# A change to a kernel

A Trainium2 kernel in raw Bass. Each change is traced through the code before it is run; then its result is given, and at the end why.

## The inputs

From the reference program:

~~~python
D_MODEL = 1024
BATCH = 1
SEQ = 256
DEPTH = 2
HEAD_DIM = 64
MEM_HEADS = 4
MEM_WIDTH = MEM_HEADS * HEAD_DIM
SB_HEADS = (D_MODEL - MEM_WIDTH) // (2 * HEAD_DIM)
MOBA_HEADS = SB_HEADS
SB_WIDTH = SB_HEADS * HEAD_DIM
MOBA_WIDTH = MOBA_HEADS * HEAD_DIM
MIX_WIDTH = SB_WIDTH + MOBA_WIDTH + MEM_WIDTH
IN_COLS = 4 * SB_WIDTH + 4 * MOBA_WIDTH + 2 * MEM_WIDTH
MEM_LEN = 256
SB_BLOCK = 128
MOBA_BLOCK = 256
MOBA_TOPK = 3
MOBA_Q_CHUNK = 64
ROPE_THETA = 500000.0
ROPE_DIMS = HEAD_DIM // 4
NORM_EPS = 1e-6
NEG_INF = -1e30
DEPTH_2 = 1
BLOCK = 128
N_META = 16
META_PAD = BLOCK - N_META
WINDOW = 128
ROPE_THETA_2 = 10000.0
RMS_EPS = 1e-6
NEG_INF_2 = -1e30
SWA_Q_HEADS = 16
SWA_KV_HEADS = 4
SWA_GROUP = SWA_Q_HEADS // SWA_KV_HEADS
SWA_WIDTH = SWA_Q_HEADS * HEAD_DIM
DIFF_HEADS = 8
DIFF_V_DIM = 2 * HEAD_DIM
DIFF_WIDTH = DIFF_HEADS * DIFF_V_DIM
D_FF = ((8 * D_MODEL // 3 + 255) // 256) * 256
QA_COLS = SWA_Q_HEADS * HEAD_DIM
KA_COLS = SWA_KV_HEADS * HEAD_DIM
def setup_inputs(seed=0):
    out = dict(first_inputs(seed))
    for name, value in second_inputs(seed + 1).items():
        if name != "x":
            out[name + "_2"] = value
    return out
def setup_inputs(seed=0):
    import zlib
    import numpy as np
    out = dict(_drawn_inputs(seed))
    spreads = {}
    factors = {'norm_g': 3.161,
     'mem_norm_g': 8.0,
     'attn_sink_2': 64.0,
     'diff_subln_gain_2': 3.383,
     'post_mix_gain_2': 3.394,
     'pre_ffn_gain_2': 3.45,
     'post_ffn_gain_2': 16.605}
    for name, (base, spread) in spreads.items():
        noise = np.random.default_rng([zlib.crc32(name.encode()), seed]).standard_normal(out[name].shape)
        drawn = base * np.exp(spread * noise) if base else spread * noise
        out[name] = __import__('jax').numpy.asarray(drawn.astype(out[name].dtype))
    for name, factor in factors.items():
        out[name] = (out[name] * factor).astype(out[name].dtype)
    return out
~~~

## The kernel

This version passes the check below. Parts that the changes do not touch are left out, as marked.

~~~python
import math
from contextlib import ExitStack
import numpy as np
import concourse.bass as bass
from concourse import mybir
F32 = mybir.dt.float32
F32R = mybir.dt.float32r
BF16 = mybir.dt.bfloat16
ACT = mybir.ActivationFunctionType
ALU = mybir.AluOpType
AX = mybir.AxisListType
P = 128
D = 1024
T = 256
NT = T // P
KC = D // P
DEPTH = 2
DH = 64
MEM_HEADS = 4
MEMW = MEM_HEADS * DH
SBW = (D - MEMW) // 2
ROPE1 = DH // 4
THETA1, THETA2 = 500000.0, 10000.0
EPS = 1e-6
NEG = -1e30
META = 16
KVH = 4
QA, KA, VA = 1024, 256, 256
QB = KB = VB = 1024
IN2 = QA + KA + VA + QB + KB + VB + 2 * D
DIFF_HEADS = 8
DFF = ((8 * D // 3 + 255) // 256) * 256
LAMBDA_INIT = 0.8 - 0.6 * math.exp(-0.3 * 0)
SCALE = DH ** -0.5
NSLOT = 5
NRAW = 4
UK = 2
NSTAGE = 3
NGAIN = 2
SMALL_BANK = 6
SMALL = 6
SPLIT_AHEAD = 3
SPLIT_LAST = ("diff", "mb", "wo", "bswa", "mkv")
C_ID, C_TRI, C_ONE = 0, 128, 256
# ... lines 45 to 48 left out
C_COSM = C_SIN2 + NT * DH
C_SINM = C_COSM + DH
C_END = C_SINM + DH
B_ID, B_SB, B_LOW, B_UP, B_END = 0, 128, 256, 384, 512
# ... lines 53 to 58 left out
    def angles(pos, theta, dims):
        inv = np.float32(theta) ** (-np.arange(dims // 2, dtype=np.float32) * np.float32(2.0)
                                    / np.float32(dims))
        a = pos.astype(np.float32)[:, None] * inv.astype(np.float32)[None, :]
        c, s = np.cos(a.astype(np.float64)), np.sin(a.astype(np.float64))
        return np.concatenate([c, c], 1), np.concatenate([-s, s], 1)
# ... lines 65 to 81 left out
KINDS = {
# ... lines 83 to 88 left out
class Plan:
    def __init__(self):
        self.groups, self.steps, self.units = [], [], []
        self.bank_user = {}
        self.count = dict.fromkeys(("attn", "evac_act", "evac_dve", "jobs", "softs", "sbs", "outs", "batches",
                                    "his", "gated", "roped", "pts", "blends", "norms", "rstd", "norm_done",
                                    "groups", "silus", "turns"), 0)
    def next(self, name, n=1):
        self.count[name] += n
        return self.count[name]
    def group(self, kind, banks, units, **kw):
        g = dict(kind=kind, banks=banks, t_done=[], free=[], **kw)
        if kind in KINDS:
            g["ga"] = self.next("attn") - 1
            g["by"] = "evac_act"
        elif kind in ("mkv", "metakv"):
# ... lines 105 to 115 left out
SLOTS = {
# ... lines 117 to 119 left out
               turn_mix=(7.5,)),
    "mem": dict(turn_qk=(1,), gate=(0.25, 2.25), scores=(1.75, 1.75, 4.25, 4.25), turn_p=(4, 5.25, 6.5, 7.5),
                out=(5.75, 6.75, 7.75, 8.75), turn_mix=(11.5,)),
    "swa": dict(turn_qk=(3.25, 2.75), scores=(4.5, 4.5, 6.5, 6.5), turn_p=(5.5, 6, 7.5, 8),
                out=(6.25, 7, 8.25, 9), turn_mix=(10.5,)),
    "diff": dict(turn_qk=(1.5, 2.5), scores=(4.25, 4.25), blend=(6.25,), turn_p=(7.75,), out=(8.75,),
                 turn_mix=(9.75,)),
}
def attention_slots(g):
    slots = {}
    jobs = [dict(g=g, a=a) for a in range(4)]
    for a in (0, 2):
        jobs[a]["mate"] = jobs[a + 1]
    for what, places in SLOTS[g["kind"]].items():
        for n, at in enumerate(places):
            if what == "turn_qk":
                s = dict(g=g, part=n)
            elif what == "gate":
                s = dict(g=g, t=n)
            elif what == "turn_mix":
                s = dict(g=g)
            else:
                s = jobs[n]
            slots.setdefault(at, []).append((what, s))
    return slots
def lay_out(timeline):
# ... lines 146 to 148 left out
    for what, arg in timeline:
        if what in ("unit", "unit_a") or (what == "unit_b" and arg["g"]["kind"] == "metakv"):
            order.append(arg)
    begun = ended = split = 0
    held = len(order)
    def splits(most=len(order)):
        nonlocal split
        while split < min(most, held) and split < begun + SPLIT_AHEAD and split < ended + NSLOT:
            steps.append(("split", order[split]))
            split += 1
# ... lines 159 to 173 left out
            if g["kind"] in ("mb", "swa", "diff") and tile == 1:
# ... lines 175 to 183 left out
    for what, arg in timeline:
# ... lines 185 to 204 left out
def number(pl, steps):
    slot_dmas = [0] * NRAW
    reader = {}
    probs_reader = {}
    outs_of_pt = []
# ... lines 210 to 219 left out
    def ring(s, free, of=""):
        n = len(ring_free)
        s[of + "bank"] = SMALL_BANK + n % 2
        s[of + "bank_free"] = ring_free[n - 2] if n >= 2 else None
        ring_free.append(free)
    for what, s in steps:
        g = s.get("g") if isinstance(s, dict) else None
        if what in ("unit", "unit_end"):
# ... lines 228 to 233 left out
                if tile or g["kind"] == "metakv":
# ... lines 235 to 293 left out
        elif what == "turn_p":
            s["batch"] = pl.next("batches") - 1
            s["pt"] = pl.next("pts") - 1
            ring(s, ("pt_ready", s["pt"] + 1))
            s["pt_free"] = outs_of_pt[s["pt"] - 2] if s["pt"] >= 2 else None
            probs_reader[s["j"] % 4] = ("tp_done", s["batch"] + 1)
            if g["kind"] in ("swa", "diff"):
                meta_turned[s["j"] % 2] = s["pt"] + 1
        elif what == "out":
            s["o"] = pl.next("outs") - 1
            ring(s, ("out_used", s["o"] + 1), "out_")
            if g["kind"] == "mem":
                last_mem = g
            s["first_out"] = "last_out" not in g
# ... lines 308 to 312 left out
        elif what in ("norm", "addnorm", "metanorm"):
# ... lines 314 to 333 left out
        if what in ("turn_norm", "turn_meta", "turn_f", "turn_mix"):
# ... lines 335 to 352 left out
def make_plan(W):
    pl = Plan()
    line = []
    def cols(w, rows, *ranges):
        return (w, rows, ranges)
    def add(gi):
        line.extend(("unit", u) for u in gi["units"])
    def units_of(loads_of, operand):
        return [((c, c + UK), loads_of(c), operand) for c in range(0, KC, UK)]
    def norm(what="norm", **kw):
        N = dict(**kw)
        return [(what, dict(norm=N, t=t)) for t in range(1 if what == "metanorm" else NT)]
    def norm_turns(source, dest, t):
        return [("turn_norm", dict(source=source, dest=dest, t=t, c=c)) for c in range(0, KC, 4)]
    def tile_by_tile(units, between=()):
        line.extend(("unit_a", u) for u in units)
        line.extend(between)
        line.extend(("unit_b", u) for u in units)
    w1 = [W["w_in"][layer] for layer in range(DEPTH)]
    pairs = 0
    def banks():
        nonlocal pairs
        pairs += 1
        return (0, 1) if pairs % 2 else (2, 3)
    def memory_norm():
        return (norm(source="mem", dest="mem_n"),
                [turn for t in range(NT) for turn in norm_turns("mem_n", "m", t)])
    def memory_keys(layer, extra):
        g = pl.group("mkv", banks(), units_of(
            lambda c: [(0, 1, W["w_mem_kv"][layer], c, 0, 0, 2 * MEMW)], "m"), layer=layer)
        side(g, extra)
        return ("turn_mk", dict(mkv=g))
    def side(gi, extra):
        for n, u in enumerate(gi["units"]):
            line.append(("unit", u))
            line.extend(extra.get(n, []))
    def head_group(layer, kind, p):
        base = {"sb": 0, "mb": 4 * SBW, "mem": 8 * SBW}[kind]
        if kind == "mem":
            def loads(c):
                return [(0, 1, w1[layer], c, base, 0, 512)]
            mix = [("mix", 6), ("mix", 7)]
        else:
            def loads(c):
                return [(0, 4, w1[layer], c, base + p * P, SBW, P)]
            mix = [("mix", {"sb": 0, "mb": 3}[kind] + p)]
        return pl.group(kind, banks(), units_of(loads, "h"), layer=layer, pair=p, mix=mix)
    def meta_group(n):
        c0 = ([QA] + [QA + KA + VA + QB + k * 512 for k in range(4)])[n]
        return pl.group("metakv", (n % 4,), units_of(lambda c: [(0, 1, W["w_in_2"], c, c0, 0, 512)],
                                                     "m"), n=n)
# ... lines 404 to 434 left out
        outs = [pl.group("wo", banks(), units_of(
            lambda c, n=n: [(0, 1, W["w_out"][layer], c, n * 512, 0, 512)], "mix"),
            layer=layer, n=n) for n in range(2)]
# ... lines 438 to 461 left out
    for kv in range(KVH):
        def loads(c, kv=kv):
            return [(0, 1, w2, c, kv * 256, 0, 256), (256, 2, w2, c, QA + kv * DH, KA, DH)]
# ... lines 465 to 467 left out
        def loads(c, d=d):
            return [(0, 3, w2, c, QA + KA + VA + d * P, QB, P)]
# ... lines 470 to 496 left out
        def loads(c, j=j):
            return [(0, 2, W["w_ffn_in_2"], c, j * 256, DFF, 256)]
        fin.append((j, units_of(loads, "h")))
    fo = [pl.group("fout", (n, 2 + n), [], n=n) for n in range(2)]
    def outs_of(j):
        return [dict(loads=[(0, 1, W["w_ffn_out_2"], 2 * j, n * 512, 0, 512)],
                     operand="f", chunks=(2 * j, 2 * j + UK), g=fo[n],
                     first=(j == 0), last=(j == nf - 1)) for n in range(2)]
# ... lines 505 to 529 left out
    pl.steps = lay_out(line)
    number(pl, pl.steps)
    return pl
def build(nc, A, out):
    W = dict(w_in=[A["w_in"][i] for i in range(DEPTH)], w_mem_kv=[A["w_mem_kv"][i] for i in range(DEPTH)],
# ... lines 535 to 537 left out
    pl = make_plan(W)
    U, STEPS = pl.units, pl.steps
# ... lines 540 to 543 left out
    with ctx:
        def sb(name, shape, dt=F32):
            return ctx.enter_context(nc.sbuf_tensor(name, shape, dt))
        def sem(name):
            return ctx.enter_context(nc.semaphore(name))
        psum = ctx.enter_context(nc.psum_tensor("psum", [P, 8, 512], F32))
# ... lines 550 to 557 left out
        S_hi = {"h": sb("h_hi", [P, KC, T], F32R), "m": sb("m_hi", [P, KC, T], F32R),
                "mix": sb("mix_hi", [P, KC, T], F32R)}
        S_lo = {"h": sb("h_lo", [P, KC, T], F32R), "m": sb("m_lo", [P, KC, T], F32R),
                "mix": sb("mix_lo", [P, KC, T], F32R)}
        S_hi["f"], S_lo["f"] = S_hi["m"], S_lo["m"]
        gain = sb("gain", [P, NGAIN, D])
        stage = sb("stage", [P, NSTAGE, NT, 512])
# ... lines 565 to 569 left out
        probs = sb("probs", [P, 4, NT, 272])
        p_t = sb("p_t", [P, 2, 512])
        p_tm = sb("p_tm", [P, 2, NT * P])
# ... lines 573 to 575 left out
        stats = sb("stats", [P, 4, 8])
        rec = sb("rec", [P, 4, 4])
        nstat = sb("nstat", [P, 32])
        sinks = sb("sinks", [P, 32])
# ... lines 580 to 585 left out
        gflat = gates[:].rearrange("p t d -> p (t d)")
# ... lines 587 to 590 left out
        META_VA, META_KB, META_VB, META_K2 = KA, KA + VA, KA + VA + KB, KA + VA + KB + VB
        memory_turned = max(s["batch"] for what, s in STEPS if what == "turn_norm" and s["source"] == "mem_n") + 1
        meta_kv = gflat[0:META, 0:META_K2 + 2 * KA]
        SRC = {"x": x, "xn": xn, "mem": mem_v, "mem_n": mem_n}
# ... lines 595 to 606 left out
        unit_used = sem("unit_used")
# ... lines 608 to 613 left out
        turned = sem("turned")
        pt_ready = sem("pt_ready")
        turned_hi = sem("turned_hi")
        tp_done = sem("tp_done")
        scores_done = sem("scores_done")
        negmax = sem("negmax")
        probs_ready = sem("probs_ready")
# ... lines 621 to 624 left out
        out_done = sem("out_done")
        out_used = sem("out_used")
# ... lines 627 to 629 left out
        silu_ready = sem("silu_ready")
        meta_roped = max(s["roped"] for what, s in STEPS if what == "rope_meta")
        gates_ready = sem("gates_ready")
        meta_padded = sem("meta_padded")
        warm_zero = sem("warm_zero")
        lam_sums = sem("lam_sums")
        lam_exp = sem("lam_exp")
# ... lines 637 to 642 left out
        SEM = dict(s_x0=s_x[0], s_x1=s_x[1], s_small=s_small, s_meta=s_meta,
                   group_done=group_done, unit_used=unit_used,
                   evac_act=evac_act, evac_dve=evac_dve, norm_done=norm_done, tp_done=tp_done,
                   out_done=out_done, blended=blended, s_mem=s_mem, turned=turned, out_used=out_used,
                   pt_ready=pt_ready)
        def wait(eng, what):
            if what is not None:
                eng.wait_ge(SEM[what[0]], what[1])
        def rows(w, c):
            return w[c * P:(c + UK) * P, :].rearrange("(k p) n -> p k n", p=P)
# ... lines 653 to 660 left out
        for i, (what, s) in enumerate(STEPS):
# ... lines 662 to 691 left out
        def load_gain(eng, n):
            src, slot = gain_loads[n]
            if n >= NGAIN:
                eng.wait_ge(*gain_freed[n - NGAIN])
            eng.dma_start(gain[:, slot, :], src.partition_broadcast(P).rearrange("p a n -> p (a n)"))\
               .then_inc(s_gain[slot] if n else s_gain_first, 16)
        def bank_free(eng, g, t):
            prev = g["prev"][t]
            if prev is not None and prev[0]["by"]:
                eng.wait_ge(SEM[prev[0]["by"]], prev[0]["free"][prev[1]])
# ... lines 702 to 713 left out
            src = psum[:, bank, 0:n * width].rearrange("p (c w) -> p c w", c=n)
            return (S_hi[name][:, c:c + n, lo:hi], S_lo[name][:, c:c + n, lo:hi]), src
        by_ga = {g["ga"]: g for g in pl.groups if "ga" in g}
        ffn = [g for g in pl.groups if g["kind"] == "ffn"]
        ffn_turned = [s["batch"] + 1 for what, s in STEPS if what == "turn_f"]
        block = ctx.enter_context(nc.Block())
        @block.sync
# ... lines 721 to 760 left out
            def link(ins):
                order[0] += 1
                ins.then_inc(pool_order, 1)
                pool.wait_ge(pool_order, order[0])
# ... lines 765 to 843 left out
        def _(pe):
            def spin(times, n):
                for _ in range(times):
                    nc.tensor.matmul(psum[:, 5, 0:n], p_t[:, 0, 0:P], p_t[:, 0, 0:n], start=True, stop=True,
                                     skip_group_check=True)
# ... lines 849 to 851 left out
            def turn(pairs):
                for o, i, n in pairs:
                    last = nc.tensor.transpose(o, i, cf[0:n, C_ID:C_ID + n])
                last.then_inc(tp_done, 1)
            where = {}
            for i, (what, s) in enumerate(STEPS):
# ... lines 858 to 907 left out
                elif what == "turn_qk":
                    g = s["g"]
                    K = KINDS[g["kind"]]
# ... lines 911 to 933 left out
                elif what == "scores" and "mate" in s:
# ... lines 935 to 947 left out
                    def mm(o, l, r, start, stop=True):
                        return nc.tensor.matmul(o, l, r, start=start, stop=stop, skip_group_check=True)
                    idb = cb[:, B_ID:B_ID + P]
                    def query(h):
                        lo = 64 * (h["a"] % 2)
                        qoff = (h["a"] // 2) * T if kind in ("swa", "mem") else 0
                        return qk[lo:lo + 64, g["ga"] % 2, qoff:qoff + T]
                    def key(h):
                        lo = 64 * (h["a"] % 2)
                        if kind == "mem":
                            return km_t[lo:lo + 64, h["a"] // 2, :]
                        return qk[lo:lo + 64, g["ga"] % 2, koff:koff + (T + META if kind in ("swa", "diff") else T)]
                    if kind == "sb":
# ... lines 961 to 964 left out
                        for h in pair:
                            S = psum[:, 4 + h["j"] % 2]
                            mm(S[:, 0:P], idb, cb[:, B_SB:B_SB + P], False, False)
                            mm(S[:, T:T + P], idb, cb[:, B_SB:B_SB + P], False, True).then_inc(scores_done, 1)
                    elif kind == "mb":
# ... lines 970 to 973 left out
                        for h in pair:
                            S = psum[:, 4 + h["j"] % 2]
# ... lines 976 to 983 left out
                    else:
                        for t in range(NT):
                            for h in pair:
                                last = mm(psum[:, 2 + 2 * (h["j"] % 2) + t, 0:T + META],
                                          query(h)[:, t * P:(t + 1) * P], key(h), True, kind == "diff")
                                if kind == "diff" and t == NT - 1:
                                    last.then_inc(scores_done, 1)
                        if kind == "swa":
                            for h in pair:
                                for t in range(NT):
                                    m = B_LOW if t == 0 else B_UP
                                    at = P if t == 0 else 0
                                    last = mm(psum[:, 2 + 2 * (h["j"] % 2) + t, at:at + P], idb, cb[:, m:m + P],
                                              False, True)
                                last.then_inc(scores_done, 1)
                elif what == "later":
                    j = s["j"]
                    pe.wait_ge(sb_soft, s["sb"] + 1)
                    S = psum[:, 4 + j % 2]
# ... lines 1003 to 1005 left out
                    nc.tensor.matmul(S[:, P:T], cf[:, C_ONE:C_ONE + P], r[:, T:384], start=False, stop=True,
                                     skip_group_check=True).then_inc(sb_sum, 1)
                elif what == "turn_p":
                    g = s["g"]
                    kind, j, b = g["kind"], s["j"], s["batch"]
                    wait(pe, s["bank_free"])
                    if kind == "diff":
                        pe.wait_ge(blended, s["blended"])
                    else:
                        pe.wait_ge(probs_ready, j + 1)
                    pr = probs[:, j % 4]
                    blocks = [(0, 0), (1, 0), (1, 1)] if kind == "mb" else [(0, 0), (0, 1), (1, 0), (1, 1)]
                    todo = [(psum[:, s["bank"], n * P:(n + 1) * P], pr[:, t, k * P:(k + 1) * P], P)
                            for n, (t, k) in enumerate(blocks)]
                    if kind in ("swa", "diff"):
                        todo += [(psum[0:META, 2 + 2 * (j % 2) + t, 384:512], pr[:, t, T:T + META], P)
                                 for t in range(NT)]
                    turn(todo)
                elif what == "out":
                    g = s["g"]
                    kind, j, o = g["kind"], s["j"], s["o"]
                    vs = stage[:, g["ga"] % NSTAGE]
                    wide = P if kind == "diff" else DH
                    if kind == "mem":
                        vs, v0 = mkv, MEMW + s["a"] * DH
                    else:
                        v0 = KINDS[kind]["v"] + (s["a"] * DH if kind in ("sb", "mb") else 0)
                    if kind == "swa":
                        vm = gflat[:, META_VA + g["kv"] * DH:META_VA + (g["kv"] + 1) * DH]
                    elif kind == "diff":
                        vm = gflat[:, META_VB + g["d"] * P:META_VB + (g["d"] + 1) * P]
                    if kind == "sb":
                        pe.wait_ge(probs_ready, j + 1)
                        src = probs[:, j % 4].rearrange("p t k -> p (t k)")
                        blocks = [[(0, 0)], [(1, 0), (2, 1)]]
                    else:
                        pe.wait_ge(pt_ready, s["pt"] + 1)
                        src = p_t[:, s["pt"] % 2]
                        blocks = [[(0, 0)], [(1, 0), (2, 1)]] if kind == "mb" \
                            else [[(0, 0), (1, 1)], [(2, 0), (3, 1)]]
                    wait(pe, s["out_bank_free"])
                    for t in range(NT):
                        dst = psum[:, s["out_bank"], t * wide:(t + 1) * wide]
                        for n, (blk, kt) in enumerate(blocks[t]):
                            end = n == len(blocks[t]) - 1 and kind not in ("swa", "diff")
                            last = nc.tensor.matmul(dst, src[:, blk * P:(blk + 1) * P], vs[:, kt, v0:v0 + wide],
                                                    start=(n == 0), stop=end)
                        if kind in ("swa", "diff"):
                            last = nc.tensor.matmul(dst, p_tm[:, s["pt"] % 2, t * P:(t + 1) * P], vm,
                                                    start=False, stop=True)
                    last.then_inc(out_done, 1)
                elif what == "turn_mix":
                    g = s["g"]
                    b = s["batch"]
                    wait(pe, s["bank_free"])
                    pe.wait_ge(out_used, g["last_out"])
                    turn([(psum[:, s["bank"], (c * NT + t) * P:(c * NT + t + 1) * P],
                              o_st[:, g["ga"] % 2, t, c * P:(c + 1) * P], P)
                             for c in range(len(g["mix"])) for t in range(NT)])
# ... lines 1065 to 1069 left out
                elif what == "settle":
                    pe.wait_ge(probs_ready, pl.count["jobs"])
        @block.scalar
        def _(act):
            order = [0]
            def link(ins):
                order[0] += 1
                ins.then_inc(act_order, 1)
                act.wait_ge(act_order, order[0])
            def split(u):
                act.wait_ge(w_landed[u["raw"]], u["landed"])
                if u["u"] >= NSLOT:
                    act.wait_ge(unit_used, u["u"] - NSLOT + 1)
                n = u["width"]
                nc.scalar.activation(w_hi[:, u["slot"], :, 0:n], raw[:, u["raw"], :, 0:n], ACT.Copy)\
                    .then_inc(hi_ready, 1)
            nc.scalar.preload_act_table_set("natural_log_exp_and_others")
            act.wait_ge(eps_set, 1)
            for i, (what, s) in enumerate(STEPS):
                if what == "split":
# ... lines 1090 to 1113 left out
                elif what == "evac":
# ... lines 1115 to 1119 left out
                    if kind in KINDS:
                        K = KINDS[kind]
# ... lines 1122 to 1161 left out
                elif what == "scores":
# ... lines 1163 to 1165 left out
                    if kind == "sb":
                        S = psum[:, 4 + j % 2, 0:384]
# ... lines 1168 to 1172 left out
                    else:
                        act.wait_ge(negmax, s["soft"] + 1)
                        stt = stats[:, j % 4]
                        for t in range(NT):
# ... lines 1177 to 1184 left out
                        if kind == "swa":
                            last = nc.scalar.activation(stt[:, 6:8], stt[:, 4:6], ACT.Exp)
                        last.then_inc(probs_ready, 1)
                elif what == "later":
                    j = s["j"]
                    act.wait_ge(sb_sum, s["sb"] + 1)
                    pr = probs[:, j % 4].rearrange("p t k -> p (t k)")[:, 0:384]
                    nc.scalar.activation(pr, psum[:, 4 + j % 2, 0:384], ACT.Exp).then_inc(probs_ready, 1)
                elif what == "turn_p":
                    kind = s["g"]["kind"]
                    act.wait_ge(tp_done, s["batch"] + 1)
                    if s["pt"] >= 2:
                        act.wait_ge(out_done, s["pt_free"])
                    n = 384 if kind == "mb" else 512
                    last = nc.scalar.activation(p_t[:, s["pt"] % 2, 0:n], psum[:, s["bank"], 0:n], ACT.Copy)
                    if kind in ("swa", "diff"):
                        b0 = 2 + 2 * (s["j"] % 2)
                        last = nc.scalar.activation(p_tm[0:META, s["pt"] % 2, :].rearrange("p (t q) -> p t q", t=NT),
                                                    psum[0:META, b0:b0 + 2, 384:512], ACT.Copy)
                    last.then_inc(pt_ready, 1)
                elif what == "out" and s["g"]["kind"] == "diff":
                    act.wait_ge(out_done, s["o"] + 1)
                    d = s["g"]["d"]
                    c = 4 * (d % 4)
# ... lines 1209 to 1217 left out
        def _(dve):
            order = [0]
            def link(ins):
                order[0] += 1
                ins.then_inc(dve_order, 1)
                dve.wait_ge(dve_order, order[0])
            def split(u):
                dve.wait_ge(w_landed[u["raw"]], u["landed"])
                dve.wait_ge(hi_ready, u["u"] + 1)
                if u["u"] >= NSLOT:
                    dve.wait_ge(unit_used, u["u"] - NSLOT + 1)
                n = u["width"]
                nc.vector.tensor_tensor(w_lo[:, u["slot"], :, 0:n], raw[:, u["raw"], :, 0:n],
                                        w_hi[:, u["slot"], :, 0:n].bitcast(F32), ALU.subtract)\
                    .then_inc(lo_ready, 1)
            nc.vector.memset(eps_col[:], EPS).then_inc(eps_set, 1)
            nc.vector.memset(p_t[:, 0, :], 0.0).then_inc(warm_zero, 1)
            for i, (what, s) in enumerate(STEPS):
# ... lines 1236 to 1286 left out
                        nc.vector.tensor_copy(qk[:, g["ga"] % 2, 0:n0], psum[:, s["bank"], 0:n0]).then_inc(turned, 1)
                    else:
                        nc.vector.tensor_copy(qk[:, g["ga"] % 2, q_n:q_n + T + META],
                                              psum[:, s["bank"], 0:T + META]).then_inc(turned, 1)
                elif what == "turn_mk":
                    if s["mem_before"]:
                        dve.wait_ge(scores_done, s["mem_before"]["last_scores"])
                    dve.wait_ge(tp_done, s["batch"] + 1)
                    nc.vector.tensor_copy(km_t[:].rearrange("p c k -> p (c k)"), psum[:, s["bank"], :])\
                        .then_inc(turned, 1)
                elif what == "gate":
                    g, t = s["g"], s["t"]
# ... lines 1299 to 1303 left out
                    nc.vector.tensor_tensor(sgate[:, g["ga"] % 2, t, 0:gw], gt,
                                            stage[:, g["ga"] % NSTAGE, t, c0:c0 + gw],
                                            ALU.mult).then_inc(gate_done, 1)
                    dve.wait_ge(gate_done, s["n"] + 1)
                elif what == "scores":
# ... lines 1309 to 1311 left out
                    if kind == "sb":
# ... lines 1313 to 1315 left out
                        nc.vector.scalar_tensor_tensor(
                            out=sbt[:, j % 2], in0=psum[:, 4 + j % 2, 0:384], scalar=0.0,
                            in1=probs[:, j % 4].rearrange("p t k -> p (t k)")[:, 0:384],
                            op0=ALU.max, op1=ALU.add).then_inc(sb_soft, 1)
                        continue
                    dve.wait_ge(scores_done, j + 1)
                    if j >= 4:
                        dve.wait_ge(probs_ready, j - 3)
                    if kind == "mb":
                        nc.vector.tensor_reduce(stt[:, 0:1], psum[:, 4 + j % 2, 0:P], AX.X, ALU.max, negate=True)
# ... lines 1326 to 1331 left out
                    else:
                        b0 = 2 + 2 * (j % 2)
                        last = nc.vector.tensor_reduce(stt[:, 0:2], psum[:, b0:b0 + 2, 0:T + META], AX.X, ALU.max,
                                                       negate=True)
                        if kind == "swa":
                            hd = g["kv"] * 4 + s["a"]
                            link(last)
                            link(nc.vector.tensor_scalar(stt[:, 0:2], stt[:, 0:2], sinks[:, 16 + hd:17 + hd], None,
                                                         ALU.min))
                            last = nc.vector.tensor_scalar(stt[:, 4:6], stt[:, 0:2], sinks[:, hd:hd + 1], None,
                                                           ALU.add)
                    last.then_inc(negmax, 1)
                elif what == "blend":
                    j0 = s["j"]
                    j1 = j0 + 1
                    dve.wait_ge(probs_ready, j1 + 1)
                    nc.vector.reciprocal(rec[:, j0 % 4, 0:2], stats[:, j0 % 4, 2:4])
                    link(nc.vector.reciprocal(rec[:, j1 % 4, 0:2], stats[:, j1 % 4, 2:4]))
# ... lines 1350 to 1359 left out
                elif what == "out":
                    g = s["g"]
                    kind, j, o, a = g["kind"], s["j"], s["o"], s["a"]
                    st = o_st[:, g["ga"] % 2]
                    if s["first_out"] and g["ga"] >= 2:
                        dve.wait_ge(tp_done, by_ga[g["ga"] - 2]["mixed"])
                    if kind in ("mb", "mem", "swa"):
                        dve.wait_ge(probs_ready, j + 1)
                        if kind == "swa":
                            link(nc.vector.tensor_tensor(stats[:, j % 4, 2:4], stats[:, j % 4, 2:4],
                                                         stats[:, j % 4, 6:8], ALU.add))
                        link(nc.vector.reciprocal(rec[:, j % 4, 0:2], stats[:, j % 4, 2:4]))
                    dve.wait_ge(out_done, o + 1)
                    if kind == "sb":
                        last = nc.vector.tensor_tensor(
# ... lines 1375 to 1380 left out
                                out=st[:, t, a * DH:(a + 1) * DH], in0=psum[:, s["out_bank"], t * DH:(t + 1) * DH],
                                scalar=rec[:, j % 4, t:t + 1], in1=sgate[:, g["ga"] % 2, t, a * DH:(a + 1) * DH],
                                op0=ALU.mult, op1=ALU.mult)
                    elif kind == "swa":
                        for t in range(NT):
                            last = nc.vector.tensor_scalar(st[:, t, a * DH:(a + 1) * DH],
                                                           psum[:, s["out_bank"], t * DH:(t + 1) * DH],
                                                           rec[:, j % 4, t:t + 1], None, ALU.mult)
                    else:
                        d = g["d"]
                        c = 4 * (d % 4)
                        dve.wait_ge(head_rstd, d + 1)
                        for t in range(NT):
                            last = nc.vector.scalar_tensor_tensor(
                                out=st[:, t, 0:P], in0=psum[:, s["out_bank"], t * P:(t + 1) * P],
                                scalar=hstat[:, 16 + c + t:17 + c + t], in1=subln[:], op0=ALU.mult, op1=ALU.mult)
                    last.then_inc(out_used, 1)
                elif what == "evac":
                    g, t = s["g"], s["t"]
# ... lines 1400 to 1403 left out
                    if kind == "gates":
                        dve.wait_ge(*gain_use[i][1:])
                        dve.wait_ge(out_done, pl.count["outs"])
                    wait(dve, g["t_done"][t])
                    if kind == "wo":
                        xs = x[:, t, g["n"] * 512:(g["n"] + 1) * 512]
# ... lines 1410 to 1437 left out
_INS = ["x", "mem", "norm_g", "w_in", "mem_norm_g", "w_mem_kv", "w_out", "final_norm_g", "meta_tokens_2",
# ... lines 1439 to 1441 left out
def kernel(**inputs):
# ... lines 1443 to 1448 left out
    for name in _INS:
        a = _np.ascontiguousarray(inputs[name])
        arrays[f"in_{name}"] = a
        args[name] = nc.dram_tensor(f"in_{name}", a.shape, _mybir.dt.from_np(a.dtype), kind="ExternalInput").ap()
    out = nc.dram_tensor("out", (1, T, D), F32, kind="ExternalOutput").ap()
# ... lines 1454 to 1457 left out
~~~

## The check

Each version is built for the chip and then run in the instruction-level simulator with its race detector on. The run must end, and the outputs must be finite and agree with the reference within bounds. A version can fail by a data race, a semaphore race, a deadlock, NaN or inf, wrong values, a read of memory that it has not written, or a refusal by the build. The simulator fills memory that was never written with NaN and refuses most reads of bytes that still belong to an earlier tile.

## Change 1, to the kernel above

~~~diff
--- before.py
+++ after.py
@@ -92,7 +92,7 @@
         self.bank_user = {}
         self.count = dict.fromkeys(("attn", "evac_act", "evac_dve", "jobs", "softs", "sbs", "outs", "batches",
                                     "his", "gated", "roped", "pts", "blends", "norms", "rstd", "norm_done",
-                                    "groups", "silus", "turns"), 0)
+                                    "groups", "silus", "turns", "scales", "tms"), 0)
     def next(self, name, n=1):
         self.count[name] += n
         return self.count[name]
@@ -120,8 +120,8 @@
                turn_mix=(7.5,)),
     "mem": dict(turn_qk=(1,), gate=(0.25, 2.25), scores=(1.75, 1.75, 4.25, 4.25), turn_p=(4, 5.25, 6.5, 7.5),
                 out=(5.75, 6.75, 7.75, 8.75), turn_mix=(11.5,)),
-    "swa": dict(turn_qk=(3.25, 2.75), scores=(4.5, 4.5, 6.5, 6.5), turn_p=(5.5, 6, 7.5, 8),
-                out=(6.25, 7, 8.25, 9), turn_mix=(10.5,)),
+    "swa": dict(turn_qk=(3.25, 2.75), scores=(4.5, 4.5, 6.5, 6.5), scale=(6.5, 8.5), turn_p=(7, 7.25, 9, 9.25),
+                turn_tm=(7.25, 9.25), out_t=(8.25, 10.25)),
     "diff": dict(turn_qk=(1.5, 2.5), scores=(4.25, 4.25), blend=(6.25,), turn_p=(7.75,), out=(8.75,),
                  turn_mix=(9.75,)),
 }
@@ -130,6 +130,7 @@
     jobs = [dict(g=g, a=a) for a in range(4)]
     for a in (0, 2):
         jobs[a]["mate"] = jobs[a + 1]
+    pairs = [dict(g=g, c=n, heads=(jobs[2 * n], jobs[2 * n + 1])) for n in range(2)]
     for what, places in SLOTS[g["kind"]].items():
         for n, at in enumerate(places):
             if what == "turn_qk":
@@ -138,6 +139,8 @@
                 s = dict(g=g, t=n)
             elif what == "turn_mix":
                 s = dict(g=g)
+            elif what in ("scale", "turn_tm", "out_t"):
+                s = pairs[n]
             else:
                 s = jobs[n]
             slots.setdefault(at, []).append((what, s))
@@ -297,8 +300,29 @@
             ring(s, ("pt_ready", s["pt"] + 1))
             s["pt_free"] = outs_of_pt[s["pt"] - 2] if s["pt"] >= 2 else None
             probs_reader[s["j"] % 4] = ("tp_done", s["batch"] + 1)
-            if g["kind"] in ("swa", "diff"):
+            if g["kind"] == "diff":
                 meta_turned[s["j"] % 2] = s["pt"] + 1
+        elif what == "scale":
+            s["scaled"] = pl.next("scales")
+            for h in s["heads"]:
+                h["scaled"] = s["scaled"]
+        elif what == "turn_tm":
+            s["batch"] = pl.next("batches") - 1
+            s["tm"] = pl.next("tms")
+            ring(s, ("tm_ready", s["tm"]))
+            assert s["heads"][0]["pt"] % 2 == 0 and s["heads"][1]["pt"] == s["heads"][0]["pt"] + 1
+            for h in s["heads"]:
+                probs_reader[h["j"] % 4] = ("tp_done", s["batch"] + 1)
+        elif what == "out_t":
+            s["o"] = pl.next("outs") - 1
+            s["hi"] = pl.next("his")
+            s["turned"] = pl.next("turns")
+            ring(s, ("turned", s["turned"]), "out_")
+            g["last_out"] = s["o"] + 1
+            outs_of_pt.extend([s["o"] + 1] * 2)
+            name, c = g["mix"][s["c"]]
+            last = [reader[p]["u"] + 1 for p in [(name, c, t) for t in range(NT)] if p in reader]
+            s["dest_free"] = ("unit_used", max(last)) if last else None
         elif what == "out":
             s["o"] = pl.next("outs") - 1
             ring(s, ("out_used", s["o"] + 1), "out_")
@@ -630,6 +654,8 @@
         silu_ready = sem("silu_ready")
         meta_roped = max(s["roped"] for what, s in STEPS if what == "rope_meta")
         gates_ready = sem("gates_ready")
+        scaled = sem("scaled")
+        tm_ready = sem("tm_ready")
         meta_padded = sem("meta_padded")
         warm_zero = sem("warm_zero")
         lam_sums = sem("lam_sums")
@@ -644,7 +670,7 @@
                    group_done=group_done, unit_used=unit_used,
                    evac_act=evac_act, evac_dve=evac_dve, norm_done=norm_done, tp_done=tp_done,
                    out_done=out_done, blended=blended, s_mem=s_mem, turned=turned, out_used=out_used,
-                   pt_ready=pt_ready)
+                   pt_ready=pt_ready, tm_ready=tm_ready)
         def wait(eng, what):
             if what is not None:
                 eng.wait_ge(SEM[what[0]], what[1])
@@ -714,6 +740,9 @@
             src = psum[:, bank, 0:n * width].rearrange("p (c w) -> p c w", c=n)
             return (S_hi[name][:, c:c + n, lo:hi], S_lo[name][:, c:c + n, lo:hi]), src
         by_ga = {g["ga"]: g for g in pl.groups if "ga" in g}
+        def mixed_before(ga):
+            last = [g["mixed"] for g in by_ga.values() if g["ga"] < ga and g["ga"] % 2 == ga % 2 and "mixed" in g]
+            return max(last)
         ffn = [g for g in pl.groups if g["kind"] == "ffn"]
         ffn_turned = [s["batch"] + 1 for what, s in STEPS if what == "turn_f"]
         block = ctx.enter_context(nc.Block())
@@ -1011,16 +1040,42 @@
                     wait(pe, s["bank_free"])
                     if kind == "diff":
                         pe.wait_ge(blended, s["blended"])
+                    elif kind == "swa":
+                        pe.wait_ge(scaled, s["scaled"])
                     else:
                         pe.wait_ge(probs_ready, j + 1)
                     pr = probs[:, j % 4]
-                    blocks = [(0, 0), (1, 0), (1, 1)] if kind == "mb" else [(0, 0), (0, 1), (1, 0), (1, 1)]
+                    blocks = [(0, 0), (1, 0), (1, 1)] if kind == "mb" else \
+                        [(0, 0), (1, 0), (0, 1), (1, 1)] if kind == "swa" else [(0, 0), (0, 1), (1, 0), (1, 1)]
                     todo = [(psum[:, s["bank"], n * P:(n + 1) * P], pr[:, t, k * P:(k + 1) * P], P)
                             for n, (t, k) in enumerate(blocks)]
-                    if kind in ("swa", "diff"):
+                    if kind == "diff":
                         todo += [(psum[0:META, 2 + 2 * (j % 2) + t, 384:512], pr[:, t, T:T + META], P)
                                  for t in range(NT)]
                     turn(todo)
+                elif what == "turn_tm":
+                    wait(pe, s["bank_free"])
+                    pe.wait_ge(scaled, s["scaled"])
+                    turn([(psum[0:META, s["bank"], (2 * n + t) * P:(2 * n + t + 1) * P],
+                           probs[:, h["j"] % 4, t, T:T + META], P)
+                          for n, h in enumerate(s["heads"]) for t in range(NT)])
+                elif what == "out_t":
+                    g = s["g"]
+                    vs = stage[:, g["ga"] % NSTAGE]
+                    v0 = KINDS["swa"]["v"]
+                    pe.wait_ge(pt_ready, s["heads"][1]["pt"] + 1)
+                    pe.wait_ge(tm_ready, s["tm"])
+                    wait(pe, s["out_bank_free"])
+                    keys = [(vs[:, kt, v0:v0 + DH], p_t, slice(kt * T, (kt + 1) * T)) for kt in range(NT)]
+                    keys.append((gflat[:, META_VA + g["kv"] * DH:META_VA + (g["kv"] + 1) * DH], p_tm, slice(0, T)))
+                    for n, (value, prob, at) in enumerate(keys):
+                        for i, h in enumerate(s["heads"]):
+                            last = nc.tensor.matmul(psum[DH * i:DH * (i + 1), s["out_bank"], 0:T], value,
+                                                    prob[:, h["pt"] % 2, at], start=(n == 0), stop=(n == 2),
+                                                    skip_group_check=True)
+                    last.then_inc(out_done, 1)
+                    for t in range(NT):
+                        where[g["mix"][s["c"]] + (t,)] = s["turned"]
                 elif what == "out":
                     g = s["g"]
                     kind, j, o = g["kind"], s["j"], s["o"]
@@ -1030,9 +1085,7 @@
                         vs, v0 = mkv, MEMW + s["a"] * DH
                     else:
                         v0 = KINDS[kind]["v"] + (s["a"] * DH if kind in ("sb", "mb") else 0)
-                    if kind == "swa":
-                        vm = gflat[:, META_VA + g["kv"] * DH:META_VA + (g["kv"] + 1) * DH]
-                    elif kind == "diff":
+                    if kind == "diff":
                         vm = gflat[:, META_VB + g["d"] * P:META_VB + (g["d"] + 1) * P]
                     if kind == "sb":
                         pe.wait_ge(probs_ready, j + 1)
@@ -1047,10 +1100,10 @@
                     for t in range(NT):
                         dst = psum[:, s["out_bank"], t * wide:(t + 1) * wide]
                         for n, (blk, kt) in enumerate(blocks[t]):
-                            end = n == len(blocks[t]) - 1 and kind not in ("swa", "diff")
+                            end = n == len(blocks[t]) - 1 and kind != "diff"
                             last = nc.tensor.matmul(dst, src[:, blk * P:(blk + 1) * P], vs[:, kt, v0:v0 + wide],
                                                     start=(n == 0), stop=end)
-                        if kind in ("swa", "diff"):
+                        if kind == "diff":
                             last = nc.tensor.matmul(dst, p_tm[:, s["pt"] % 2, t * P:(t + 1) * P], vm,
                                                     start=False, stop=True)
                     last.then_inc(out_done, 1)
@@ -1197,11 +1250,23 @@
                         act.wait_ge(out_done, s["pt_free"])
                     n = 384 if kind == "mb" else 512
                     last = nc.scalar.activation(p_t[:, s["pt"] % 2, 0:n], psum[:, s["bank"], 0:n], ACT.Copy)
-                    if kind in ("swa", "diff"):
+                    if kind == "diff":
                         b0 = 2 + 2 * (s["j"] % 2)
                         last = nc.scalar.activation(p_tm[0:META, s["pt"] % 2, :].rearrange("p (t q) -> p t q", t=NT),
                                                     psum[0:META, b0:b0 + 2, 384:512], ACT.Copy)
                     last.then_inc(pt_ready, 1)
+                elif what == "turn_tm":
+                    act.wait_ge(tp_done, s["batch"] + 1)
+                    if s["heads"][1]["pt"] >= 2:
+                        act.wait_ge(out_done, s["heads"][1]["pt_free"])
+                    nc.scalar.activation(p_tm[0:META].rearrange("p n q -> p (n q)"), psum[0:META, s["bank"], :],
+                                         ACT.Copy).then_inc(tm_ready, 1)
+                elif what == "out_t":
+                    act.wait_ge(out_done, s["o"] + 1)
+                    wait(act, s["dest_free"])
+                    name, c = s["g"]["mix"][s["c"]]
+                    nc.scalar.activation(S_hi[name][:, c, :], psum[:, s["out_bank"], 0:T], ACT.Copy)\
+                        .then_inc(turned_hi, 1)
                 elif what == "out" and s["g"]["kind"] == "diff":
                     act.wait_ge(out_done, s["o"] + 1)
                     d = s["g"]["d"]
@@ -1318,6 +1383,23 @@
                             in1=probs[:, j % 4].rearrange("p t k -> p (t k)")[:, 0:384],
                             op0=ALU.max, op1=ALU.add).then_inc(sb_soft, 1)
                         continue
+                    if kind == "swa":
+                        if "mate" not in s:
+                            continue
+                        dve.wait_ge(scores_done, j + 2)
+                        dve.wait_ge(probs_ready, j - 2)
+                        two = stats[:, j % 4:j % 4 + 2]
+                        hd = g["kv"] * 4 + s["a"]
+                        link(nc.vector.tensor_reduce(
+                            two[:, :, 0:2],
+                            psum[:, 2:6, 0:T + META].rearrange("p (h t) k -> p h t k", h=2), AX.X, ALU.max, negate=True))
+                        link(nc.vector.tensor_tensor(
+                            two[:, :, 0:2], two[:, :, 0:2],
+                            sinks[:, 16 + hd:18 + hd].unsqueeze(2).to_broadcast([P, 2, NT]), ALU.min))
+                        nc.vector.tensor_tensor(two[:, :, 4:6], two[:, :, 0:2],
+                                                sinks[:, hd:hd + 2].unsqueeze(2).to_broadcast([P, 2, NT]),
+                                                ALU.add).then_inc(negmax, 2)
+                        continue
                     dve.wait_ge(scores_done, j + 1)
                     if j >= 4:
                         dve.wait_ge(probs_ready, j - 3)
@@ -1333,14 +1415,21 @@
                         b0 = 2 + 2 * (j % 2)
                         last = nc.vector.tensor_reduce(stt[:, 0:2], psum[:, b0:b0 + 2, 0:T + META], AX.X, ALU.max,
                                                        negate=True)
-                        if kind == "swa":
-                            hd = g["kv"] * 4 + s["a"]
-                            link(last)
-                            link(nc.vector.tensor_scalar(stt[:, 0:2], stt[:, 0:2], sinks[:, 16 + hd:17 + hd], None,
-                                                         ALU.min))
-                            last = nc.vector.tensor_scalar(stt[:, 4:6], stt[:, 0:2], sinks[:, hd:hd + 1], None,
-                                                           ALU.add)
                     last.then_inc(negmax, 1)
+                elif what == "scale":
+                    j = s["heads"][0]["j"]
+                    dve.wait_ge(probs_ready, j + 2)
+                    two, inv = stats[:, j % 4:j % 4 + 2], rec[:, j % 4:j % 4 + 2, 0:NT]
+                    link(nc.vector.tensor_tensor(two[:, :, 2:4], two[:, :, 2:4], two[:, :, 6:8], ALU.add))
+                    link(nc.vector.reciprocal(inv, two[:, :, 2:4]))
+                    pr = probs[:, j % 4:j % 4 + 2]
+                    nc.vector.tensor_tensor(pr, pr, inv.unsqueeze(3).to_broadcast([P, 2, NT, T + META]), ALU.mult)\
+                        .then_inc(scaled, 1)
+                elif what == "out_t":
+                    dve.wait_ge(turned_hi, s["hi"])
+                    name, c = s["g"]["mix"][s["c"]]
+                    nc.vector.tensor_tensor(S_lo[name][:, c, :], psum[:, s["out_bank"], 0:T],
+                                            S_hi[name][:, c, :].bitcast(F32), ALU.subtract).then_inc(turned, 1)
                 elif what == "blend":
                     j0 = s["j"]
                     j1 = j0 + 1
@@ -1362,12 +1451,9 @@
                     kind, j, o, a = g["kind"], s["j"], s["o"], s["a"]
                     st = o_st[:, g["ga"] % 2]
                     if s["first_out"] and g["ga"] >= 2:
-                        dve.wait_ge(tp_done, by_ga[g["ga"] - 2]["mixed"])
-                    if kind in ("mb", "mem", "swa"):
+                        dve.wait_ge(tp_done, mixed_before(g["ga"]))
+                    if kind in ("mb", "mem"):
                         dve.wait_ge(probs_ready, j + 1)
-                        if kind == "swa":
-                            link(nc.vector.tensor_tensor(stats[:, j % 4, 2:4], stats[:, j % 4, 2:4],
-                                                         stats[:, j % 4, 6:8], ALU.add))
                         link(nc.vector.reciprocal(rec[:, j % 4, 0:2], stats[:, j % 4, 2:4]))
                     dve.wait_ge(out_done, o + 1)
                     if kind == "sb":
@@ -1381,11 +1467,6 @@
                                 out=st[:, t, a * DH:(a + 1) * DH], in0=psum[:, s["out_bank"], t * DH:(t + 1) * DH],
                                 scalar=rec[:, j % 4, t:t + 1], in1=sgate[:, g["ga"] % 2, t, a * DH:(a + 1) * DH],
                                 op0=ALU.mult, op1=ALU.mult)
-                    elif kind == "swa":
-                        for t in range(NT):
-                            last = nc.vector.tensor_scalar(st[:, t, a * DH:(a + 1) * DH],
-                                                           psum[:, s["out_bank"], t * DH:(t + 1) * DH],
-                                                           rec[:, j % 4, t:t + 1], None, ALU.mult)
                     else:
                         d = g["d"]
                         c = 4 * (d % 4)
~~~

### Trace

1. The hunks in order:
 - `Plan.count`: adds the counters `scales` and `tms`.
 - `SLOTS["swa"]`: drops `out` and `turn_mix`; adds `scale` (6.5, 8.5), `turn_tm` (7.25, 9.25) and `out_t` (8.25, 10.25); `turn_p` becomes 7, 7.25, 9, 9.25.
 - `attention_slots`: two `pairs` dicts, each with two heads.
 - `number`: `meta_turned` for diff only; new numbering for `scale`, `turn_tm`, `out_t`.
 - Semaphores `scaled` and `tm_ready`; `SEM` gains `tm_ready`; new `mixed_before`.
 - PE: swa `turn_p` waits on `scaled` with another block order; `turn_tm` puts meta blocks in a ring bank; `out_t` writes two 64-partition outputs.
 - PE `out`: swa parts removed.
 - ACT: `turn_tm` fills `p_tm`; `out_t` fills `S_hi`.
 - DVE: paired swa maxima in `stats`; `scale` on `probs`; `out_t` fills `S_lo`; swa parts of `out` removed.

2. Slot order in one group. Pair 0: scores 4.5, scale 6.5, turn_p 7 and 7.25, turn_tm 7.25, out_t 8.25. Within 7.25 the dict order puts `turn_p` first, so `heads[1]["pt"]` exists when `turn_tm` asserts on it. Pair 1: scores 6.5, scale 8.5, turn_p 9 and 9.25, out_t 10.25. Its `outs_of_pt[pt - 2]` was filled by `outs_of_pt.extend([s["o"] + 1] * 2)` at 8.25. Global placement is in `lay_out`, partly left out.

3. Paired maxima: is the right bank read? PE writes banks `2 + 2 * (j % 2) + t`. For even j these are 2, 3 and then 4, 5; `psum[:, 2:6, 0:T + META]` viewed as (h t) matches. `stats[:, j % 4:j % 4 + 2]` is 0:2 or 2:4. The wait `scores_done, j + 2` covers both heads. The previous users of the slots are j-4 and j-3, and `probs_ready, j - 2` covers j-3. Sinks: the largest `hd` in a mate is 14, so columns 30:32 of 32. `.then_inc(negmax, 2)` replaces two increments of one; ACT waits `soft + 1` for each job, and both are met by that one. The Trainium skill's overview ("Trainium Kernel Development and Optimization") states compute semaphores increment by 1; whether the builder refuses a 2 is not shown, so this stays a small risk.

4. `scale`: are the dependent DVE operations ordered? The sum add and the reciprocal are both wrapped in `link`, which waits on `dve_order`; the multiply then reads finished `rec`. Shapes: `inv` is [P,2,2], broadcast to [P,2,2,272], the same as `pr`, with three free dimensions. ACT wrote `stats` columns 2:4 and 6:8 before `probs_ready, j + 2`. PE waits for `scaled` before transposing. Closed.

5. Block order. `[(0, 0), (1, 0), (0, 1), (1, 1)]` puts key block 0 in columns 0:256 and key block 1 in 256:512, each with query tiles 0 and 1. `slice(kt * T, (kt + 1) * T)` reads exactly these. Meta: `(2 * n + t) * P` flattens to `p_tm` slot n, columns t*128; the parity assertion makes `h["pt"] % 2` equal n. The values agree with the old sum, with the reciprocal applied earlier.

6. Does the second head's `start=True` clear the first head's accumulation? Head 0 writes partitions 0:64, head 1 writes 64:128 of the same bank. The PSUM page limits a first matmul's clearing to the 32-partition quadrants it writes, so the groups are independent. Different column tiles may share a bank. The result, [head dim, query], has 128 partitions and 256 columns, the shape of `S_hi[name][:, c, :]`. Closed.

7. `p_tm` reuse. Pair 1's `turn_tm` writes both slots after `out_done` reaches pair 0's `o + 1`, from `heads[1]["pt_free"]`. The reader is `out_t`, whose last matmul increments `out_done`. ACT then DVE read the output bank in turn: ACT waits `out_done`, DVE waits `turned_hi`. The ring entry is `("turned", s["turned"])`, incremented by DVE's subtraction. Closed.

8. Is each counter matched by its increments? `out_t` executes `s["o"] = pl.next("outs") - 1`. Its PE part increments `out_done` once, so `out_done` stays in step with `outs`. Its DVE part increments only `turned`. The old swa `out` also ended in `last.then_inc(out_used, 1)`; no new line replaces that increment.

9. Who still counts `out_used` by `outs`? In `number`, the unchanged `out` branch has `ring(s, ("out_used", s["o"] + 1), "out_")`. PE `turn_mix` has `pe.wait_ge(out_used, g["last_out"])`. Let N be the number of `out` steps before swa; `out_used` reaches N. Four kv groups (`KVH = 4`) with two `out_t` each advance `outs` to N+8 while `out_used` remains N. The first diff `out` then has o = N+8, and its ring entry demands `out_used >= N+9`. DVE's diff `out` raises `out_used` only to N+1.

10. Does diff come after swa? The timeline lines are left out. Two printed facts point there: `for kv in range(KVH)` precedes the diff loop in `make_plan`, and `mixed_before` replaces `by_ga[g["ga"] - 2]["mixed"]`, needed only if some group with `out` steps follows swa groups, which no longer have `mixed`. Interleaving would also leave some diff behind at least one `out_t`.

11. First trip after swa. The first diff `out` takes, say, bank 6. Two ring entries later, a PE step reusing that bank waits for `out_used >= N+9`, or diff's `turn_mix` waits for its `last_out` (its assignment in `out` is left out; the ring entry is printed). At most one increment per diff `out` can follow, and eight diff heads give at most N+8 even if all of them ran. That is below N+9. PE therefore stops in its in-order stream; DVE waits for later `tp_done` or `out_done`. This is independent of timing.

12. Remaining places. `mixed_before` has a nonempty list for diff, since earlier sb, mb and mem groups of both parities retain `turn_mix`. `evac` of gates waits `out_done` for `count["outs"]`, which counts correctly. `dest_free` precedes ACT's write, and DVE follows through `turned_hi`.

13. Weighing: the new arithmetic and buffers close. The lost `out_used` increment, against a number still taken from `outs`, leaves diff's waits eight short on every schedule with swa ahead of diff. The forecast is a hang in the first diff heads. What remains open is the unseen group order and the increment of 2.

Verdict before the run: it deadlocks (chance of passing: 6 in 100).

### Result

The version deadlocked.

~~~text
DeadlockException: Deadlock detected!
simulate(): machine quiescent with 17 timeline(s) still parked — deadlock:
  core 0 I-10466: parked on SemWait { wait: SyncWait { sync_type: semaphore, id: 125, ant_name: Some("turned_hi"), wait_mode: sem_ge_imm, wait_value: Some(45), wait_reg: None }, receive_overhead_ns: 7 }
  core 0 I-430: parked on SemWait { wait: SyncWait { sync_type: semaphore, id: 115, ant_name: Some("lo_ready"), wait_mode: sem_ge_imm, wait_value: Some(134), wait_reg: None }, receive_overhead_ns: 0 }
  core 0 I-4448: parked on SemWait { wait: SyncWait { sync_type: semaphore, id: 135, ant_name: Some("out_used"), wait_mode: sem_ge_imm, wait_value: Some(41), wait_reg: None }, receive_overhead_ns: 12 }
  core 0 I-8371: parked on SemWait { wait: SyncWait { sync_type: semaphore, id: 126, ant_name: Some("tp_done"), wait_mode: sem_ge_imm, wait_value: Some(111), wait_reg: None }, receive_overhead_ns: 4 }
[cut]
~~~

## Trying a fix

Steps 8, 9 and 11 found it: `out_used` parked at 41 is 32 earlier `out` steps plus eight `out_t` plus one, likely the first diff's `turn_mix`. Splitting the subtraction by query tile supplies the missing increment and keeps every `outs`-based count valid.

~~~diff
--- before.py
+++ after.py
@@ -1429,6 +1429,8 @@
                     dve.wait_ge(turned_hi, s["hi"])
                     name, c = s["g"]["mix"][s["c"]]
-                    nc.vector.tensor_tensor(S_lo[name][:, c, :], psum[:, s["out_bank"], 0:T],
-                                            S_hi[name][:, c, :].bitcast(F32), ALU.subtract).then_inc(turned, 1)
+                    for t, done in enumerate((out_used, turned)):
+                        at = slice(t * P, (t + 1) * P)
+                        nc.vector.tensor_tensor(S_lo[name][:, c, at], psum[:, s["out_bank"], at],
+                                                S_hi[name][:, c, at].bitcast(F32), ALU.subtract).then_inc(done, 1)
                 elif what == "blend":
                     j0 = s["j"]
~~~

Each `out_t` now raises `out_used` once and `turned` once, so the first diff output brings `out_used` to 41. The last half carries `turned`, as other two-tile loops carry their increment on the last instruction, so both halves precede the release of the bank and of `S_lo`. The halves are disjoint and add no storage. Diff steps after the old stop, partly left out, could still hide a second fault; passing is likely. Chance of passing: 82 in 100.

The patched version passed the check.

The run confirms that the added increment lets the program end with right values and no race in the simulator; the patched version was not run on a chip. The patch cures the fault: each `out_t` now makes the increment that its number from `outs` promises. It gives up the single whole-width subtraction, now two. The forecast's unseen second fault did not appear. Which PE step was parked stays a likely reading.

## Why change 1 failed

The deciding rule comes from the code: a threshold must count increments that are issued. Before the change, the swa `out` branch ended in `last.then_inc(out_used, 1)`, sixteen times in all, once for each number it drew from `outs`, and that kept the semaphore in step with the counter. A chip would hang too, since no schedule supplies the missing increments; not run there.

The trace in hindsight. The forecast was right. Steps 8, 9 and 11 decided it, through the unraised `out_used` and a threshold that diff's own increments cannot reach. Step 10 inferred swa before diff from printed hints, since the timeline is left out; the value in the message agrees with it, given 32 earlier `out` steps. That 32 is counted from 6 sb, 6 mb and 4 mem heads in each of two layers, because the sb and mb slots are left out. Step 11 left ring wait or `turn_mix` open, and the message does not name the step. It also expected DVE to stop on `tp_done` or `out_done`; the message shows a parked `turned_hi` wait, which the printed code places on DVE. The doubt in step 3 about `.then_inc(negmax, 2)` is settled for the build and simulator, as the patched version keeps it; the skill page's increment-by-1 rule for compute semaphores still stands against it, and a chip was not run.

To carry over. When a step kind gets a new form that keeps drawing from a shared plan counter, list every semaphore whose thresholds use that counter and check that the new form still raises each one as often as it advances the counter, or that those thresholds no longer count it.
